# A change to a kernel

A Trainium2 kernel in raw Bass. Each change is traced through the code before it is run; then its result is given, and at the end why.

## The inputs

From the reference program:

~~~python
D_MODEL = 1024
BATCH = 1
SEQ = 512
DEPTH = 2
GRID_W = 64
NUM_MIXERS = 2
HEAD_DIM = 64
MIX_WIDTH = D_MODEL
A_HEADS = MIX_WIDTH // HEAD_DIM
A_WIN_ROWS = 8
A_WIN_COLS = 16
B_Q_HEADS = MIX_WIDTH // HEAD_DIM
B_KV_HEADS = 4
B_QBLK = 128
ROPE_THETA = 10000.0
ROPE_SECTION = HEAD_DIM // 2
PLE_DIM = 256
NORM_EPS = 1e-6
DEPTH_2 = 1
NSA_HEADS = 8
NSA_KV = 2
NSA_REP = NSA_HEADS // NSA_KV
RWKV_HEADS = 8
NSA_WIDTH = NSA_HEADS * HEAD_DIM
RWKV_WIDTH = RWKV_HEADS * HEAD_DIM
MIX_WIDTH_2 = NSA_WIDTH + RWKV_WIDTH
KV_WIDTH = NSA_KV * HEAD_DIM
ROPE_DIM = HEAD_DIM // 4
ROPE_THETA_2 = 500000.0
CMP_BLOCK = 32
CMP_STRIDE = 16
CMP_HIDDEN = 256
SEL_BLOCK = 64
SEL_TOPK = 8
WINDOW = 512
Q_BLOCK = 128
DECAY_RANK = 64
ICLR_RANK = 64
RWKV_SHIFT_WIDTH = 3 * RWKV_WIDTH + DECAY_RANK + ICLR_RANK
IN_SIZES = (NSA_WIDTH, KV_WIDTH, KV_WIDTH, KV_WIDTH, KV_WIDTH, KV_WIDTH, KV_WIDTH,
            3 * NSA_HEADS, NSA_WIDTH, RWKV_SHIFT_WIDTH, RWKV_WIDTH)
RMS_EPS = 1e-6
def setup_inputs(seed=0):
    out = dict(first_inputs(seed))
    for name, value in second_inputs(seed + 1).items():
        if name != "x":
            out[name + "_2"] = value
    return out
def setup_inputs(seed=0):
    import zlib
    import numpy as np
    out = dict(_drawn_inputs(seed))
    spreads = {}
    factors = {'norm_g': 5.456,
     'a_rpb': 6.865,
     'b_q_norm': 8.0,
     'b_k_norm': 8.0,
     'ple_norm_g': 12.869,
     'cmp_pos_k_2': 8.0,
     'cmp_w1_k_2': 3.064,
     'cmp_w2_k_2': 2.768,
     'cmp_pos_v_2': 5.071,
     'decay_up_2': 8.0,
     'k_k_2': 21.249,
     'gn_w_2': 2.815,
     'gn_b_2': 7.459}
    for name, (base, spread) in spreads.items():
        noise = np.random.default_rng([zlib.crc32(name.encode()), seed]).standard_normal(out[name].shape)
        drawn = base * np.exp(spread * noise) if base else spread * noise
        out[name] = __import__('jax').numpy.asarray(drawn.astype(out[name].dtype))
    for name, factor in factors.items():
        out[name] = (out[name] * factor).astype(out[name].dtype)
    return out
~~~

## The kernel

This version passes the check below. Parts that the changes do not touch are left out, as marked.

~~~python
import math
from contextlib import ExitStack
import numpy as np
import concourse.bass as bass
from concourse import mybir
F32 = mybir.dt.float32
F32R = mybir.dt.float32r
BF16 = mybir.dt.bfloat16
I32 = mybir.dt.int32
ALU = mybir.AluOpType
ACT = mybir.ActivationFunctionType
X = mybir.AxisListType.X
P = 128
D = 1024
T = 512
NT = T // P
KB = D // P
HD = 64
# ... lines 19 to 75 left out
def program(nc, A, out):
    ctx = ExitStack()
    with ctx:
# ... lines 79 to 90 left out
        hT = sb2("hT", [P, KB, T], (0, KB * T))
# ... lines 92 to 105 left out
        def C(name):
            o, n = CAT[name]
            return cst[:, o:o + n]
        def ap(base, dims, off=0):
            return bass.AP(base.tensor, base.offset + off, [list(base.ap[0])] + [list(d) for d in dims])
# ... lines 111 to 113 left out
        ident = C("ident")
# ... lines 115 to 133 left out
        halves, HI, splits = [], {}, []
# ... lines 135 to 170 left out
        for part in range(2):
# ... lines 172 to 193 left out
        def W3(name):
            n = HI[name]
            k, m = halves[n][1]
            return parts(high_slot(n)[:, 0:k * m], raw_slot(n)[:, 0:k * m], k)
        filled = sem("filled")
# ... lines 199 to 219 left out
        def S(name):
            if name not in made:
                made[name] = sem(name)
            return made[name]
        order, slot, J, who, nth, count = [], {}, {}, {}, {}, {"a": 0, "v": 0}
        def take(eng, key):
            eng.wait_ge(filled, J[key] + 1)
            return bank[slot[key]]
        given = {"a": 0, "v": 0}
        def give(ins, key):
            given[who[key]] += 1
            assert nth[key] == given[who[key]], (key, nth[key], given)
            ins.then_inc(drained[who[key]], 1)
        def evacuated(eng, key):
            eng.wait_ge(drained[who[key]], nth[key])
# ... lines 235 to 237 left out
        G = area(12288, 4096).rearrange("p (j t) -> p j t", j=8)
# ... lines 239 to 263 left out
        spB = area(27648, 256)
# ... lines 265 to 300 left out
        rF, kF, vF, Gr = four(0), four(2048), four(4096), four(6144)
# ... lines 302 to 306 left out
        sq = yF
# ... lines 308 to 341 left out
        def _(pe):
            def begin(key, consumer, apart=False):
                n = len(order)
                if n >= NBANK:
                    evacuated(pe, order[n - NBANK])
                order.append(key)
                if not apart:
                    opened.append(key)
                slot[key], who[key] = n % NBANK, consumer
                return bank[slot[key]]
            opened = []
            def end(ins, key=None):
                key = key or opened.pop(0)
                J[key] = len(J)
                count[who[key]] += 1
                nth[key] = count[who[key]]
                ins.then_inc(filled, 1)
            def mm(o, l, r, start, stop):
                return nc.tensor.matmul(o, l, r, start=start, stop=stop)
# ... lines 361 to 377 left out
            def three(o, left, right, start, stop):
                mm(o, left[0], right[0], start, False)
                mm(o, left[0], right[1], False, False)
                return mm(o, left[1], right[0], False, stop)
            def fm3(key, consumer, name, c0, act, ready=None, read=None):
                b = begin(key, consumer)
                w = W3(name)
                for k in range(KB):
                    if ready:
                        ready(k)
                    ins = three(b[:, :], [v[:, k, c0:c0 + P] for v in w], [v[:, k, :] for v in act], k == 0, k == KB - 1)
                    if read and k % 2 and k < KB - 1:
                        ins.then_inc(S(read), 1)
                end(ins)
            def tm3(key, consumer, w, i, c0, act, nk=KB, ready=None, m=256):
                b = begin(key, consumer)
                for k in range(nk):
                    if ready:
                        ready(k)
                    ins = three(b[:, 0:m], [v[:, k, i * P:(i + 1) * P] for v in act], [v[:, k, c0:c0 + m] for v in w],
                                k == 0, k == nk - 1)
                end(ins)
            def tail(jobs, tag):
                for i in range(3):
                    jobs(i)
# ... lines 403 to 416 stand in the diff
                return parts(hTf, low[tag], KB)
            def out_proj(tag, l):
                act = parts(o_high, hTf, KB)
                def ready(k):
                    pe.wait_ge(S("o_low"), 8 * l + k + 1)
                for n in range(4):
                    need3((tag, n))
                    def jobs(i):
                        tm3((tag, n, i), "v", W3((tag, n)), i, 0, act, ready=ready if (n, i) == (0, 0) else None)
                    if n < 3:
                        for i in range(NT):
                            jobs(i)
                    else:
                        tail(jobs, f"ple{l}")
                    used3((tag, n))
                    if n == 0:
                        pe.wait_ge(s_p[l], 16 * NT)
                        for k in range(2):
                            b = begin(("pT", l, k), "v")
                            for i in range(NT):
                                ins = nc.tensor.transpose(b[:, i * P:(i + 1) * P], p_tm[:, i, k * P:(k + 1) * P], ident)
                            end(ins)
            def ple(l, after):
                act = act3(f"ple{l}")
                pw = parts(pw_hi, pw_lo, 2)
                pT = tuple(rounded(v[:, :, :]) for v in (p_T, p_lo))
                for n in range(4):
                    need3(("PG", l, n))
# ... lines 445 to 455 stand in the diff
                        for i in range(NT):
                            jobs(i)
                    used3(("PG", l, n))
# ... lines 459 to 462 left out
            end(nc.tensor.transpose(b[:, 0:P], vrow[:, :], ident))
# ... lines 464 to 466 left out
            for n in AORD:
                need3(("A", n))
                if n == AORD[0]:
                    for i in range(NT):
                        def ready(k):
                            if k % 4 == 0:
                                pe.wait_ge(S("lo_norm0"), 2 * i + k // 4 + 1)
                        tm3(("Av", n, i), "a", W3(("A", n)), i, 0, act, ready=ready)
                        if i == 0:
                            turn("norm0", 3)
                elif n in range(8, 12):
                    for i in range(NT):
                        tm3(("Av", n, i), "a", W3(("A", n)), i, 0, act)
# ... lines 480 to 503 left out
            def pvA(j):
# ... lines 505 to 515 left out
                for kt, q, o in ((3, 448, 3 * P), (0, 0, 2 * P + 64)):
                    for e in range(2):
                        ins = mm(b[64 * e:64 * e + 64, q:q + 64], values(kt, 2 * j + e), ptA[:, j % 2, e, 1, o:o + 64],
                                 True, True)
                end(ins)
            def spreadA(j):
                pe.wait_ge(S("A_spread"), j + 1)
                b = begin(("AZ", j), "v")
                for t in range(3):
                    nc.tensor.transpose(b[:, 64 + t * P:64 + (t + 1) * P], hT[:, j, t * P:(t + 1) * P], ident)
                for q, o in ((448, 0), (0, 64)):
                    ins = mm(b[:, q:q + 64], hT[:, j, 3 * P:], ident[:, o:o + 64], True, True)
# ... lines 528 to 538 left out
            out_proj("AO", 0)
            ple(0, "norm1")
            act = act3("norm1")
# ... lines 542 to 548 stand in the diff
                else:
                    for s in range(2):
                        fm3(("B", n, s), "v", ("B", n), s * P, act)
                        if (n, s) == (9, 0):
                            for i in range(NT):
                                pe.wait_ge(S("B_rope_k"), i + 1)
                                b = begin(("BkT", i), "v")
                                for g in range(4):
                                    ins = nc.tensor.transpose(b[:, g * P:(g + 1) * P], kD[:, i, g * P:(g + 1) * P], ident)
                                end(ins)
                used3(("B", n))
            def turn_qB(i, hf):
                pe.wait_ge(S("B_rope"), i + 1)
                b = begin(("BqT", i, hf), "v")
                for q in range(4):
                    o = (4 * hf + q) * P
                    ins = nc.tensor.transpose(b[:, q * P:(q + 1) * P], qB[:, i, o:o + P], ident)
                end(ins)
            q_parts = [rounded(v[:, :, :]) for v in (qT, hT)]
            k_parts = [rounded(v[:, :, :]) for v in (kTB, kTB_lo)]
            def scoresB(s):
# ... lines 570 to 574 left out
                for i in (2 * (s % 2), 2 * (s % 2) + 1):
                    bs = [begin(("BS", 4 * s + 2 * (i % 2) + e), "a") for e in range(2)]
                    last = [None, None]
                    for a, c in ((0, 0), (0, 1), (1, 0)):
                        for e in range(2):
                            es = slice(64 * e, 64 * e + 64)
                            last[e] = mm(bs[e][:, :], q_parts[a][es, j, i * P:(i + 1) * P], k_parts[c][es, j // 2, :],
                                         (a, c) == (0, 0), a == 1)
                    for ins in last:
# ... lines 584 to 593 stand in the diff
                for m in range(4):
                    u = 4 * s + m
                    evacuated(pe, ("BS", u))
                    b = begin(("BT", u), "a")
                    for k in range(4):
                        ins = nc.tensor.transpose(b[:, k * P:(k + 1) * P], pB[u % 8][:, k * P:(k + 1) * P], ident)
# ... lines 600 to 606 stand in the diff
                        ins = mm(b[64 * e:64 * e + 64, 0:256], vB[:, k, g * 64:g * 64 + 64], ptB[:, s % 2, e, k, :],
                                 k == 0, k == 3)
                end(ins)
            for s in range(16 + 2):
                if s < 16:
                    scoresB(s)
                if s == 1:
                    for i in range(NT):
# ... lines 615 to 621 stand in the diff
            ple(1, None)
            for hf in range(2):
# ... lines 624 to 637 stand in the diff
                for i in range(NT):
                    tm3((key, i), "a", W3(name), i, 0, act2)
                used3(name)
# ... lines 641 to 645 left out
            fm3("bg", "a", "Cbg", 0, act2)
# ... lines 647 to 649 left out
            for ii in range(16):
                for n, name in enumerate(("W1K", "W1V")):
                    if ii % 8 == 0:
                        need((name, ii // 8))
                    ins = mm(b[64 * n:64 * n + 64, 0:256], fl[:, n, ii * 64:ii * 64 + 64], W((name, ii // 8))[:, ii % 8, :],
                             ii == 0, ii == 15)
                if ii == 7:
                    evacuated(pe, "bg")
                    bt = begin("bgT", "a")
                    for i in range(NT):
                        turned_gates = nc.tensor.transpose(bt[:, i * 24:i * 24 + 24], thC[0:24, 0, i * P:(i + 1) * P],
                                                           ident[0:24, 0:24])
# ... lines 662 to 728 left out
            def scoresN(s):
                bs = []
# ... lines 731 to 777 left out
            def project(ss):
                for s in ss:
                    name = ("R", s // 2)
                    if s % 2 == 0:
                        need3(name)
                    fm3(("R", s), "a", name, (s % 2) * P, act2)
                    if s % 2 or s == 12:
                        used3(name)
            def head_sums(key, src):
                b = begin(key, "v")
                for i in range(NT):
                    for j in range(4):
# ... lines 790 to 795 stand in the diff
                    o = (4 * i + j) * P
                    ins = nc.tensor.transpose(b[:, i * P:(i + 1) * P], bx[:, o:o + P], ident)
                end(ins)
            project([12, 4, 5])
            pe.wait_ge(S("R_twd"), 1)
            for j in range(4):
                bs = [begin((key, j), "a") for key in ("W", "A_")]
                for e in range(2):
                    es = slice(64 * e, 64 * e + 64)
                    end(mm(bs[e][:, :], wa[es, j * P:(j + 1) * P], wdad[es, :], True, True))
            project([6, 7, 0, 1])
            pe.wait_ge(S("R_sq"), 4)
            head_sums("ks", sq)
            project([2, 3])
            pe.wait_ge(S("R_kx"), 1)
            for j in range(4):
                spread("kb", j)
            project([8, 9, 10, 11])
            for s in range(4):
                if s % 2 == 0:
                    need3(("Rg", s // 2))
# ... lines 817 to 825 stand in the diff
                    evacuated(pe, (k, key[1]))
                b = begin(key, consumer)
                for h in range(8):
                    for cs in halves_c:
                        ins = mm(b[cs, h * CH:h * CH + CH], left[cs, h, :], right[cs, h, :], True, True)
                end(ins)
            def grams(i):
                for jj in range(2):
                    if i == 0:
                        pe.wait_ge(S("R_ops"), 2 * jj + 2)
                    bs = [begin(("gr", i, jj, e), "v") for e in range(2)]
                    ins = [None, None]
                    for jo in range(2):
                        j = 2 * jj + jo
                        for c in range(2):
                            t0 = i * P + CH * c
                            for m, src in enumerate((aF, iP)):
                                o = 256 * jo + P * m
                                for e in range(2):
                                    es = slice(64 * e, 64 * e + 64)
                                    ins[e] = mm(bs[e][halves_c[c], o:o + P].rearrange("p (a t) -> p a t", a=2),
# ... lines 847 to 849 left out
                bs = [begin(("gd", i, e), "v") for e in range(2)]
# ... lines 851 to 870 left out
            def state_maps(i):
                evacuated(pe, ("HG", i, 1))
                bs = [begin(("rm", i, c), "v") for c in range(2)]
# ... lines 874 to 881 left out
            def state_adds(i):
                bs = [begin(("Bm", i, c), "a") for c in range(2)]
# ... lines 884 to 893 left out
            def own_outputs(i):
                bs = [begin(("Y1", i, c), "a") for c in range(2)]
# ... lines 896 to 948 left out
            def out_part(half, n, i, pieces=4):
# ... lines 950 to 958 left out
                for k in range(k0, k0 + pieces):
                    ins = mm(b[:, :], src[:, k, i * P:(i + 1) * P], w[:, k, :], k == 0, k == 3)
# ... lines 961 to 963 left out
            def mean_job(i):
                evacuated(pe, ("Y2", i))
                b = begin(("gm", i), "v")
                end(mm(b[:, :].rearrange("p (j t) -> p j t", j=4), C("headmean"), yF[:, :, i * P:(i + 1) * P], True, True))
            def square_job(i):
                pe.wait_ge(S("R_gsq"), i + 1)
                b = begin(("gs", i), "v")
                for j in range(4):
                    ins = mm(b[:, 2 * j:2 * j + 2], sqg[:, j * P:(j + 1) * P], C("heads"), True, True)
                end(ins)
            def spread_job(i):
                pe.wait_ge(S("R_gx"), i + 1)
                b = begin(("gb", i), "v")
                for j in range(4):
                    ins = nc.tensor.transpose(b[:, j * P:(j + 1) * P], bxg[:, j * P:(j + 1) * P], ident)
                end(ins)
# ... lines 980 to 994 stand in the diff
            product(("D4", 0), "a", mA2, mD2)
            product(("A4", 0), "a", mD2, mA2)
# ... lines 997 to 1070 left out
        def _(act):
# ... lines 1072 to 1082 left out
            def square(tag, i, col, junk=junk):
# ... lines 1084 to 1089 left out
                act.sem_inc(S("ss_" + tag), 1)
# ... lines 1091 to 1095 left out
            def high(upto):
                while split[0] < len(splits) and splits[split[0]] <= upto:
                    n = splits[split[0]]
                    act.wait_ge(raw_loaded[n % NRAW], 16 * (n // NRAW + 1))
                    if split[0] >= NHI:
                        act.wait_ge(filled, half_last[splits[split[0] - NHI]] + 1)
                    m = halves[n][1][0] * halves[n][1][1]
                    nc.scalar.activation(rounded(high_slot(n)[:, 0:m]), raw_slot(n)[:, 0:m], ACT.Copy).then_inc(s_whi, 1)
                    split[0] += 1
            def high_half(tag, i, hf):
                evacuated(act, (tag, i, hf))
                nc.scalar.activation(rounded(tile_of(hTf, tag, i, hf)), tile_of(low[tag], tag, i, hf), ACT.Copy)\
                  .then_inc(S("hi_" + tag), 1)
# ... lines 1109 to 1111 left out
            def head(tag, first, drain):
                high_tile(tag, 1)
                drain(0)
                high_tile(tag, 2)
                high(first + 1)
                drain(1)
                high_tile(tag, 3)
                drain(2)
                drain(3)
# ... lines 1121 to 1145 left out
            for n in AORD[1:]:
# ... lines 1147 to 1160 left out
                else:
                    for s in range(2):
                        k = 2 * (n - 12) + s
                        b = take(act, ("A", n, s))
                        if k >= 2:
                            act.wait_ge(drained["v"], nth[("A", 12 + (k - 2) // 2, (k - 2) % 2)])
# ... lines 1167 to 1179 left out
            def ptA_copy(j):
                for u in range(4 * j, 4 * j + 3):
                    key = ("AT", u)
                    b = take(act, key)
                    if j >= 2:
                        act.wait_ge(filled, J[("AO_", j - 2)] + 1)
# ... lines 1186 to 1198 left out
            def ple(l, tag, col, after):
# ... lines 1200 to 1211 left out
                def drain(n, i):
# ... lines 1213 to 1215 left out
                    if u >= 4:
                        act.wait_ge(drained["v"], nth[("PP", l, (u - 4) // 4, (u - 4) % 4)])
                    give(nc.scalar.activation(thp[:, u % 4, :], b[:, 0:256], ACT.Tanh, scale=0.5), key)
                head(f"ple{l}", HI[("PG", l, 0)], lambda i: drain(0, i))
# ... lines 1220 to 1226 left out
                    high_tile("norm1", 0)
# ... lines 1228 to 1252 left out
            head("norm1", HI[("B", 0)], lambda i: drain_B(0, i))
            for n in range(1, 10):
# ... lines 1255 to 1258 left out
                else:
                    for s in range(2):
                        k = 2 * (n - 6) + s
                        b = take(act, ("B", n, s))
                        if k >= 2:
                            act.wait_ge(drained["v"], nth[("B", 6 + (k - 2) // 2, (k - 2) % 2)])
# ... lines 1265 to 1271 left out
            for s in range(16 + 2):
                if s < 16:
                    for u in range(4 * s, 4 * s + 4):
# ... lines 1275 to 1277 left out
                        if u >= 8:
                            act.wait_ge(filled, J[("BT", u - 8)] + 1)
# ... lines 1280 to 1285 left out
                if 1 <= s < 17:
                    for m in range(4):
                        key = ("BT", 4 * (s - 1) + m)
                        b = take(act, key)
                        if s >= 3:
                            act.wait_ge(filled, J[("BO_", s - 3)] + 1)
# ... lines 1292 to 1382 left out
            for s in range(NSTEP + 1):
                if s < NSTEP:
                    for m in range(4):
# ... lines 1386 to 1391 left out
                        if u >= 8:
                            act.wait_ge(filled, J[("NT", u - 8)] + 1)
# ... lines 1394 to 1398 left out
                if s >= 1:
                    for m in range(4):
# ... lines 1401 to 1404 left out
                        if s >= 3:
                            act.wait_ge(filled, J[("NO", s - 3)] + 1)
                        give(copy(ptN[:, (s - 1) % 2, m, 0:w], b[:, 0:w]), key)
                if s == 7:
                    high(HI[("R", 6)])
                if s == 9:
                    high(HI[("R", 2)])
            evacuated(act, ("NO", NSTEP - 1))
            act.wait_ge(S("R_rawzero"), 1)
            def fetch(ss):
                for s in ss:
# ... lines 1416 to 1423 stand in the diff
            fetch([12])
            act.wait_ge(S("R_mix"), 1)
            nc.scalar.activation(wdad[0:64, :], wdad[0:64, :], ACT.Tanh).then_inc(S("R_twd"), 1)
# ... lines 1427 to 1436 left out
            for j in range(4):
                act.wait_ge(S("R_kkraw"), j + 1)
                nc.scalar.activation(sq[:, j, :], kk[:, j, :], ACT.Square).then_inc(S("R_sq"), 1)
            fetch([0, 1])
            for j in range(4):
                act.wait_ge(S("R_cum"), j + 1)
                nc.scalar.activation(iP[:, j, :], cum[:, j, :], ACT.Exp, scale=-1.0).then_inc(S("R_P"), 1)
# ... lines 1444 to 1450 stand in the diff
                b = take(act, key)
                give(copy(dst, b[:, :].rearrange("p (h t) -> p h t", h=8)), key)
            def square_out(i):
# ... lines 1454 to 1502 left out
        def _(dve):
# ... lines 1504 to 1508 left out
            TT, TS, STT = nc.vector.tensor_tensor, nc.vector.tensor_scalar, nc.vector.scalar_tensor_tensor
# ... lines 1510 to 1531 left out
            def scale_tile(tag, col, i):
                y = rstd_tile(tag, col, i)
                if i >= 2:
                    dve.wait_ge(filled, J[(tag, i - 2, 1)] + 1)
# ... lines 1536 to 1550 left out
            def low_half(tag, i, hf, n):
                dve.wait_ge(S("hi_" + tag), n)
# ... lines 1553 to 1591 left out
            nc.vector.tensor_copy(identb[:, :], ident).then_inc(S("bf16_constants"), 1)
            nc.vector.tensor_copy(causalb[:, :], C("causal")).then_inc(S("bf16_constants"), 1)
            dve.wait_ge(S("bias_edge"), 4)
            def frontA(j):
                for u in range(4 * j, 4 * j + 4):
# ... lines 1597 to 1600 left out
                    if j >= 2:
                        dve.wait_ge(filled, J[("AT", u - 8)] + 1)
# ... lines 1603 to 1616 left out
            def last_copyA(j):
                key = ("AT", 4 * j + 3)
                b = take(dve, key)
                if j >= 2:
                    dve.wait_ge(filled, J[("AO_", j - 2)] + 1)
# ... lines 1622 to 1645 left out
            def ple(l, tag, col, after):
# ... lines 1647 to 1657 left out
                def add(n, i):
# ... lines 1659 to 1665 left out
                    STT(xs, tp[:, u % 2, :], 0.5, xs, ALU.mult, ALU.add).then_inc(S("x_ple"), 1)
# ... lines 1667 to 1678 left out
            gain_tile("norm1", 2)
            gain_tile("norm1", 3)
            low_tile3("norm1")
# ... lines 1682 to 1723 left out
            def gates_B(k):
                key = ("B", 6 + k // 2, k % 2)
                b = take(dve, key)
                dve.wait_ge(S("B_tanh"), k + 1)
                give(STT(G[:, k, :], th[:, k % 2, :], 1.0, b[:, :], ALU.add, ALU.mult), key)
            turned_B = [0]
            def low_turned(key, dst, high):
# ... lines 1731 to 1733 left out
                give(TT(rounded(dst), b[:, :].rearrange("p (j t) -> p j t", j=4), read_back(high), ALU.subtract), key)
            def low_qB(i, hf):
                at = (slice(None), slice(4 * hf, 4 * hf + 4), slice(i * P, (i + 1) * P))
                low_turned(("BqT", i, hf), hT[at], qT[at])
            rope_n = [0]
            for i in range(NT):
# ... lines 1740 to 1743 left out
                if i == NT - 1:
                    for t in range(NT):
                        ts = slice(t * P, (t + 1) * P)
                        low_turned(("BkT", t), kTB_lo[:, :, ts], kTB[:, :, ts])
# ... lines 1748 to 1766 stand in the diff
                    if u >= 8:
                        evacuated(dve, ("BS", u - 8))
                    nc.vector.tensor_reduce(stat[:, 128 + u % 8:129 + u % 8], b[:, :], X, ALU.max, negate=True)\
                        .then_inc(S("B_max"), 1)
# ... lines 1771 to 1787 stand in the diff
                    last(i)
                    if i:
                        times_gain(i - 1)
# ... lines 1791 to 1794 left out
                dve.sem_inc(S("fin_rstd"), 1)
# ... lines 1796 to 1807 left out
            ple(1, "BO", 12, final_norm)
# ... lines 1809 to 1844 left out
            for n, (src, dst) in enumerate(((q2, q2r), (kd, kd))):
                src, dst = src[:, 0], dst[:, 0]
                def part(v, o):
# ... lines 1848 to 1851 left out
                TT(r4[0], part(src, 0), tabs("cos2"), ALU.mult).then_inc(S("C_rt"), 1)
                TT(r4[1], part(src, 8), tabs("sin2"), ALU.mult).then_inc(S("C_rt"), 1)
                TT(r4[2], part(src, 8), tabs("cos2"), ALU.mult).then_inc(S("C_rt"), 1)
                TT(r4[3], part(src, 0), tabs("sin2"), ALU.mult).then_inc(S("C_rt"), 1)
                dve.wait_ge(S("C_rt"), 4 * n + 4)
                TT(part(dst, 0), r4[0], r4[1], ALU.subtract).then_inc(S("C_rope"), 1)
                TT(part(dst, 8), r4[2], r4[3], ALU.add).then_inc(S("C_rope"), 1)
# ... lines 1859 to 1882 left out
            dve.sem_inc(S("C_cmp"), 4)
# ... lines 1884 to 1886 left out
            def softmax_c(i):
                if i >= 2:
                    dve.wait_ge(filled, J[("ct", i - 2)] + 1)
# ... lines 1890 to 1947 left out
            dsts = [rF[:, j, :] for j in range(4)] + [kF[:, j, :] for j in range(4)] + [vF[:, j, :] for j in range(4)] + [wdad]
            TS(stat[:, 576:584], vec[:, V0["w0"]:V0["w0"] + 8], 0.5, None, ALU.mult).then_inc(S("R_half"), 1)
            def mix(ss):
                for s in ss:
                    m = RORD.index(s)
                    dve.wait_ge(S("R_dif"), m + 1)
                    STT(dsts[s], dif[:, m % 2, :], vcol("mu", s), raw[:, m % 3, 1:513], ALU.mult, ALU.add)\
                        .then_inc(S("R_mix"), 1)
            mix([12, 4, 5])
            for j in range(4):
                evacuated(dve, ("W", j))
                link(TS(lw[:, j, :], lw[:, j, :], -LOGC / 2, -LOGC / 2, ALU.mult, ALU.add))
                link(nc.vector.tensor_tensor_scan(cum[:, j, :], C("chunk"), lw[:, j, :], 0.0, ALU.mult, ALU.add))
                TT(lw[:, j, :], cum[:, j, :], lw[:, j, :], ALU.subtract).then_inc(S("R_cum"), 1)
            mix([6, 7])
            dve.wait_ge(S("R_mix"), 5)
            for j in range(4):
# ... lines 1965 to 1981 stand in the diff
                b = take(dve, key)
                give(TT(kk[:, j, :], kk[:, j, :], b[:, :], ALU.mult), key)
            evacuated(dve, ("kb", 3))
            dve.wait_ge(S("R_P"), 12)
            dve.wait_ge(S("R_mix"), 9)
            for j in range(4):
                link(TT(aF[:, j, :], aF[:, j, :], kk[:, j, :], ALU.mult))
                TT(aF[:, j, :], aF[:, j, :], iP[:, j, :], ALU.mult).then_inc(S("R_ar"), 1)
                STT(sq[:, j, :], rF[:, j, :], vcol("rk", j), kF[:, j, :], ALU.mult, ALU.mult).then_inc(S("R_rk"), 1)
                nc.vector.tensor_copy(PC[:, j, :], ap(cum[:, j, :], [(CH, 8)], CH - 1)).then_inc(S("R_ar"), 1)
                dve.wait_ge(S("R_ar"), 2 * j + 2)
# ... lines 1993 to 2002 stand in the diff
                def tiles(v):
                    return v.rearrange("p (i t) -> p i t", i=NT)
                if j < 3:
                    dve.wait_ge(S("R_rows_read"), j + 1)
                else:
                    dve.wait_ge(filled, J[("rg", 3)] + 1)
                STT(AR[:, j, :, 0, :], tiles(kk[:, j, :]), -1.0, tiles(lw[:, j, :]), ALU.mult, ALU.mult).then_inc(S("R_ar"), 1)
                TT(AR[:, j, :, 1, :], tiles(rF[:, j, :]), tiles(cum[:, j, :]), ALU.mult).then_inc(S("R_ar"), 1)
                dve.wait_ge(S("R_ar"), 8 + 2 * j + 2)
                dve.sem_inc(S("R_ops"), 1)
# ... lines 2013 to 2030 left out
            def centre(i):
# ... lines 2032 to 2036 left out
                dve.sem_inc(S("R_centred"), 1)
# ... lines 2038 to 2045 left out
            def finish(i):
# ... lines 2047 to 2052 left out
                for j in range(4):
                    ts = slice(i * P, (i + 1) * P)
# ... lines 2055 to 2059 left out
            def gate(i):
                dve.wait_ge(S("R_y"), 4 * i + 4)
                ts = slice(i * P, (i + 1) * P)
                STT(mixB[:, :, ts], yF[:, :, ts], 0.5, Gr[:, :, ts], ALU.mult, ALU.mult).then_inc(S("R_done"), 1)
            def masks(i):
                for jj in range(2):
                    for e in range(2):
# ... lines 2067 to 2069 left out
                        TT(ap(AE[:, h0, :], [(256, 2), (CH, 2), (1, CH)]), ap(b[:, :], [(256, 2), (0, 2), (1, CH)]),
                           ap(C("a16e16"), [(0, 2), (CH, 2), (1, CH)]), ALU.mult).then_inc(S("R_gram"), 1)
# ... lines 2072 to 2079 left out
                TT(Qa[:, :, :], mA, ap(C("ident64"), [(0, 8), (1, CH)]), ALU.add).then_inc(S("R_q1"), 1)
# ... lines 2081 to 2104 left out
            def norm_out(i):
# ... lines 2106 to 2108 left out
                STT(x[:, i, :], x[:, i, :], y, gb2[:, :], ALU.mult, ALU.mult).then_inc(S("out_ready"), 1)
            masks(0)
            dve.wait_ge(S("R_mix"), 13)
# ... lines 2112 to 2118 stand in the diff
            plus(("Q3", 0), Qa, Qb, ("Q2", 0))
            plus(("Q4", 0), Qb, Qa, ("Q3", 0))
            add_half(0, 1, 0)
# ... lines 2122 to 2167 left out
        def _(pool):
# ... lines 2169 to 2175 left out
            def lower(n0, n1=None):
                for n in range(n0, (n0 if n1 is None else n1) + 1):
                    if n in splits:
                        pool.wait_ge(s_whi, splits.index(n) + 1)
                        m = halves[n][1][0] * halves[n][1][1]
                        for o in range(0, m, m // 4):
                            r = raw_slot(n)[:, o:o + m // 4]
                            nc.gpsimd.tensor_tensor(rounded(r), r, read_back(high_slot(n)[:, o:o + m // 4]), ALU.subtract)\
                                .then_inc(s_wlo, 1)
            def low_half(tag, i, hf, n):
                pool.wait_ge(S("hi_" + tag), n)
# ... lines 2187 to 2249 left out
            for l in range(2):
# ... lines 2251 to 2267 left out
                lower(a, HI[("PG", l, 0)])
                low_tiles(f"ple{l}")
                if l == 0:
                    lower(HI[("PG", 0, 1)], HI[("B", 0)])
                    low_tiles("norm1")
                    lower(HI[("B", 1)], HI[("BO", 1)])
                else:
                    lower(HI[("PG", 1, 1)], HI["Ckv"])
                    for hf, i in ((0, 0), (0, 3), (1, 0)):
                        low_half("norm2", i, hf, 4 * hf + i + 1)
                    lower(HI["Csel"])
            nc.gpsimd.memset(kcz[:, :, :, :], 0.0).then_inc(S("C_clear"), 1)
            nc.gpsimd.memset(vcz[:, :, :, :], 0.0).then_inc(S("C_clear"), 1)
            lower(HI[("Cq", 0)])
            nc.gpsimd.memset(kz[:, :, :, :, :], 0.0).then_inc(S("C_clear"), 1)
            lower(HI[("Cq", 1)], HI[("Cog", 1)])
# ... lines 2284 to 2297 stand in the diff
            pool.dma_start(gb2[:, :], bass.AP(A["final_g_2"].tensor, 0, [[0, P], [1, D]])).then_inc(s_gb[1], 16)
        @block.sync
        def _(sp):
# ... lines 2301 to 2303 left out
            for n, (src, (k, m)) in enumerate(halves):
# ... lines 2305 to 2307 left out
                if n >= NRAW:
                    sp.wait_ge(filled, half_last[n - NRAW] + 1)
# ... lines 2310 to 2320 left out
            sp.wait_ge(filled, half_last[HI[("Rg", 1)]] + 1)
# ... lines 2322 to 2351 left out
~~~

## The check

Each version is built for the chip and then run in the instruction-level simulator with its race detector on. The run must end, and the outputs must be finite and agree with the reference within bounds. A version can fail by a data race, a semaphore race, a deadlock, NaN or inf, wrong values, a read of memory that it has not written, or a refusal by the build. The simulator fills memory that was never written with NaN and refuses most reads of bytes that still belong to an earlier tile. The race detector takes semaphore waits and drains, with what follows from them, as order. Queue order serves between TensorE's matmuls and transposes, except in the row-tile case below; on another engine it does not order a compute instruction's write after an earlier compute instruction's read, whatever the distance. It also counts as data races, when nothing orders them, two engines on one PSUM bank and 32-partition quadrant, reads included; two matmuls from different row tiles of one tiling mode into one bank and quadrant; and two Pool instructions in which different Q7 cores both read or both write the same 16 partitions, the cores being counted from each operand's start partition. A wait on an engine's compute instruction covers its earlier compute instructions. Most reads of SBUF or PSUM bytes last written under another tensor's name are refused, padding included.

## Change 1, to the kernel above

~~~diff
--- before.py
+++ after.py
@@ -403,14 +403,25 @@
                 turn(tag, 0)
                 jobs(3)
                 turn(tag, 1)
-            def head(tag, jobs):
+            def head(tag, name, key, act, behind=None):
+                w = W3(name)
                 for i in range(NT):
-                    def ready(k):
+                    ts = slice(i * P, (i + 1) * P)
+                    b = begin(key + (i,), "a")
+                    for k in range(KB):
+                        if k % 4 == 0:
+                            pe.wait_ge(S("hi_" + tag), 2 * i + k // 4 + 1)
+                        for part in w:
+                            mm(b[:, 0:256], act[0][:, k, ts], part[:, k, :], k == 0 and part is w[0], False)
+                    for k in range(KB):
                         if k % 4 == 0 and i < 3:
                             pe.wait_ge(S("lo_" + tag), 2 * i + k // 4 + 1)
                         elif k % 4 == 0:
                             pe.wait_ge(S("lo3_" + tag), k // 4 + 1)
-                    jobs(i, ready)
+                        ins = mm(b[:, 0:256], act[1][:, k, ts], w[0][:, k, :], False, k == KB - 1)
+                    end(ins)
+                    if behind:
+                        behind(i)
                     if i < 2:
                         turn(tag, i + 2)
             def act3(tag):
@@ -445,11 +456,13 @@
                     if n == 0:
                         evacuated(pe, ("pT", l, 1))
                         pe.wait_ge(S("pw_low"), l + 1)
-                    def jobs(i, ready=None):
-                        tm3(("PG", l, n, i), "a", W3(("PG", l, n)), i, 0, act, ready=ready)
+                    def embed(i):
                         tm3(("PP", l, n, i), "v", pw, i, 256 * n, pT, nk=2)
+                    def jobs(i):
+                        tm3(("PG", l, n, i), "a", W3(("PG", l, n)), i, 0, act)
+                        embed(i)
                     if n == 0:
-                        head(f"ple{l}", jobs)
+                        head(f"ple{l}", ("PG", l, 0), ("PG", l, 0), act, embed)
                     elif n == 3 and after:
                         tail(jobs, after)
                     else:
@@ -542,7 +555,7 @@
             for n in range(10):
                 need3(("B", n))
                 if n == 0:
-                    head("norm1", lambda i, ready: tm3(("B", 0, i), "a", W3(("B", 0)), i, 0, act, ready=ready))
+                    head("norm1", ("B", 0), ("B", 0), act)
                 elif n < 6:
                     for i in range(NT):
                         tm3(("B", n, i), "a", W3(("B", n)), i, 0, act)
@@ -584,10 +597,17 @@
                         end(ins)
             def spreadB(s):
                 pe.wait_ge(S("B_spread"), s + 1)
-                b = begin(("BZ", s), "v")
+                b = begin(("BO_", s - 1), "v")
                 for m in range(2):
-                    ins = nc.tensor.transpose(b[:, m * P:(m + 1) * P], spB[:, m * P:(m + 1) * P], ident)
-                end(ins)
+                    ins = nc.tensor.transpose(b[:, 256 + m * P:256 + (m + 1) * P], spB[:, m * P:(m + 1) * P], ident)
+                ins.then_inc(S("B_turned"), 1)
+                if s == 0:
+                    J[("BO_", -1)] = len(J)
+                    count["v"] += 1
+                    nth[("BO_", -1)] = count["v"]
+                    opened.pop(0)
+                    pe.sem_inc(filled, 1)
+                return b
             for i in range(NT):
                 turn_qB(i, 0)
             def transB(s):
@@ -600,7 +620,7 @@
                     end(ins)
             def pvB(s):
                 evacuated(pe, ("BT", 4 * s + 3))
-                b = begin(("BO_", s), "v")
+                b = spread_bank if s < 15 else begin(("BO_", s), "v")
                 g = s // 4
                 for k in range(4):
                     for e in range(2):
@@ -615,7 +635,7 @@
                         turn_qB(i, 1)
                 if 1 <= s < 17:
                     transB(s - 1)
-                    spreadB(s - 1)
+                    spread_bank = spreadB(s - 1)
                 if s >= 2:
                     pvB(s - 2)
             out_proj("BO", 1)
@@ -624,14 +644,23 @@
                 for i in range(NT):
                     pe.wait_ge(S("xn_norm2"), i + 1)
                     turn_half("norm2", i, hf, xn4[:, i, :])
-            def ready2(k):
-                if k % 4 == 0:
-                    pe.wait_ge(S("lo_norm2"), (2, 3)[k // 4])
-                    pe.wait_ge(S("lo3_norm2"), (2, 5)[k // 4])
             act2 = act3("norm2")
             need3("Ckv")
+            w = W3("Ckv")
+            bs = [begin(("kvc", n), "v") for n in range(2)]
+            for k in range(KB):
+                if k % 4 == 0:
+                    pe.wait_ge(S("hi_norm2"), k + 4)
+                for n in range(2):
+                    for part in w:
+                        mm(bs[n][:, :], part[:, k, n * P:n * P + P], act2[0][:, k, :], k == 0 and part is w[0], False)
             for n in range(2):
-                fm3(("kvc", n), "v", "Ckv", n * P, act2, ready2 if n == 0 else None)
+                for k in range(KB):
+                    if n == 0 and k % 4 == 0:
+                        pe.wait_ge(S("lo_norm2"), (2, 3)[k // 4])
+                        pe.wait_ge(S("lo3_norm2"), (2, 5)[k // 4])
+                    ins = mm(bs[n][:, :], w[0][:, k, n * P:n * P + P], act2[1][:, k, :], False, k == KB - 1)
+                end(ins)
             used3("Ckv")
             def tokens(name, key):
                 need3(name)
@@ -790,6 +819,9 @@
                         c = (4 * i + j) * 2
                         ins = mm(b[:, c:c + 2], src[:, j, i * P:(i + 1) * P], C("heads"), True, True)
                 end(ins)
+            def bonus_sums(j):
+                b = begin(("bb", j), "v")
+                end(mm(b[:, :], C("headmean"), sq[:, j, :], True, True))
             def spread(key, j):
                 b = begin((key, j), "v")
                 for i in range(NT):
@@ -817,9 +849,6 @@
                 fm3(("rg", s), "v", ("Rg", s // 2), (s % 2) * P, act2, read="R_rows_read" if s == 3 else None)
                 if s % 2:
                     used3(("Rg", s // 2))
-                if s == 1:
-                    pe.wait_ge(S("R_rk"), 4)
-                    head_sums("bs", sq)
             halves_c = (slice(0, CH), slice(CH, P))
             def product(key, consumer, left, right, after=()):
                 for k in after:
@@ -980,15 +1009,15 @@
             grams(0)
             token_major(0)
             out_part(0, 0, 0, 3)
-            pe.wait_ge(S("R_bx"), 1)
-            spread("bb", 0)
+            pe.wait_ge(S("R_rk"), 4)
+            bonus_sums(0)
             values(0)
-            spread("bb", 1)
+            bonus_sums(1)
             evacuated(pe, ("gd", 0, 1))
             product(("A2", 0), "a", mD, mA)
             product(("D2", 0), "a", mA, mD)
-            spread("bb", 2)
-            spread("bb", 3)
+            bonus_sums(2)
+            bonus_sums(3)
             out_part(0, 0, 0, 1)
             pe.wait_ge(S("R_q1"), 1)
             product(("Q2", 0), "v", mD2, Qa, ("D2",))
@@ -1416,8 +1445,8 @@
                     key = ("R", s)
                     b = take(act, key)
                     m = RORD.index(s)
-                    if s % 2 == 0:
-                        high(HI[("R", s // 2)] + 1)
+                    if s % 2 or s == 12:
+                        high(HI[("R", s // 2)] + 2)
                     if m >= 3:
                         act.wait_ge(S("R_mix"), m - 2)
                     give(copy(raw[:, m % 3, 1:513], b[:, :]), key)
@@ -1444,7 +1473,6 @@
                 nc.scalar.activation(lw[:, j, :], lw[:, j, :], ACT.Exp).then_inc(S("R_P"), 1)
                 nc.scalar.activation(cum[:, j, :], cum[:, j, :], ACT.Exp).then_inc(S("R_P"), 1)
             fetch([2, 3, 8, 9, 10, 11])
-            high(HI[("Rg", 1)])
             tanhs([("rg", 0), ("rg", 1)], "R_tanh")
             tanhs([("rg", 2), ("rg", 3)], "R_tanh", 2)
             def move(key, dst):
@@ -1748,19 +1776,21 @@
                 gates_B(2 * i + 1)
             for i in range(NT):
                 low_qB(i, 0)
-            def scaleB(s):
-                key = ("BZ", s)
-                g = G[:, s // 2, 256 * (s % 2):256 * (s % 2) + 256]
-                b = take(dve, key)
-                give(TT(g, g, b[:, 0:256], ALU.mult), key)
-                evacuated(dve, key)
+            def gates_pair(s):
+                return G[:, s // 2, 256 * (s % 2):256 * (s % 2) + 256]
             def outB(s):
                 key = ("BO_", s)
-                ts = slice(256 * (s % 2), 256 * (s % 2) + 256)
                 b = take(dve, key)
-                give(STT(hT[:, s // 2, ts], b[:, 0:256], 0.5, G[:, s // 2, ts], ALU.mult, ALU.mult), key)
+                if s >= 0:
+                    evacuated(dve, ("BO_", s - 1))
+                    o = hT[:, s // 2, 256 * (s % 2):256 * (s % 2) + 256]
+                    ins = STT(o, b[:, 0:256], 0.5, gates_pair(s), ALU.mult, ALU.mult)
+                if s < 15:
+                    g = gates_pair(s + 1)
+                    ins = TT(g, g, b[:, 256:512], ALU.mult)
+                give(ins, key)
             for s in range(16):
-                if s >= 3:
+                if s >= 2:
                     outB(s - 3)
                 for u in range(4 * s, 4 * s + 4):
                     b = take(dve, ("BS", u))
@@ -1771,17 +1801,15 @@
                 if s == 1:
                     for i in range(NT):
                         low_qB(i, 1)
+                evacuated(dve, ("BS", 4 * s + 3))
                 if s:
-                    scaleB(s - 1)
-                evacuated(dve, ("BS", 4 * s + 3))
+                    dve.wait_ge(S("B_turned"), s)
                 c = 136 + 4 * (s % 2)
                 link(nc.vector.reciprocal(stat[:, c + 8:c + 12], stat[:, c:c + 4]))
                 nc.vector.tensor_copy(spB.rearrange("p (m d) -> p m d", d=64), ap(stat[:, c + 8:c + 12], [(1, 4), (0, 64)]))\
                     .then_inc(S("B_spread"), 1)
-            outB(13)
-            scaleB(15)
-            outB(14)
-            outB(15)
+            for s in (13, 14, 15):
+                outB(s)
             def final_norm(last):
                 dve.wait_ge(s_gb[0], 16)
                 for i in range(NT):
@@ -1965,17 +1993,21 @@
                 TS(kk[:, j, :], kF[:, j, :], vcol("kk", j), None, ALU.mult).then_inc(S("R_kkraw"), 1)
             dve.wait_ge(S("R_kkraw"), 4)
             mix([0, 1])
-            for j in range(4):
+            def rates(j):
                 evacuated(dve, ("A_", j))
                 link(TS(aF[:, j, :], aF[:, j, :], 0.5, 0.5, ALU.mult, ALU.add))
                 link(TS(ka, aF[:, j, :], -1.0, vcol("ka", j), ALU.add, ALU.mult))
                 link(STT(kF[:, j, :], ka, 1.0, kF[:, j, :], ALU.add, ALU.mult))
+            rates(0)
+            rates(1)
             b = take(dve, "ks")
             give(TS(stat[:, 448:480], b[:, 0:32], 1e-24, None, ALU.max), "ks")
             evacuated(dve, "ks")
             rsqrt(stat[:, 480:512], stat[:, 448:480], stat[:, 512:544])
             bx3 = bx.rearrange("p (s d) -> p s d", d=64)
             nc.vector.tensor_copy(bx3, ap(stat[:, 480:512], [(1, 32), (0, 64)])).then_inc(S("R_kx"), 1)
+            rates(2)
+            rates(3)
             mix([2, 3])
             for j in range(4):
                 key = ("kb", j)
@@ -1993,10 +2025,6 @@
                 TT(iP[:, j, :], kF[:, j, :], iP[:, j, :], ALU.mult).then_inc(S("R_kap"), 1)
                 mix([8 + j])
             gatesC([("rg", 0), ("rg", 1)], "R_tanh", Gr)
-            b = take(dve, "bs")
-            give(nc.vector.tensor_copy(bx3, ap(b[:, 0:32], [(1, 32), (0, 64)])), "bs")
-            evacuated(dve, "bs")
-            dve.sem_inc(S("R_bx"), 1)
             gatesC([("rg", 2)], "R_tanh", Gr, 2)
             dve.wait_ge(S("R_kap"), 4)
             for j in range(4):
@@ -2112,7 +2140,7 @@
             for j in range(4):
                 key = ("bb", j)
                 b = take(dve, key)
-                give(TT(rF[:, j, :], vF[:, j, :], b[:, :], ALU.mult), key)
+                give(STT(rF[:, j, :], b[:, :], float(HD), vF[:, j, :], ALU.mult, ALU.mult), key)
             add_half(0, 0, 0)
             dve.wait_ge(S("R_q1"), 1)
             plus(("Q2", 0), Qb, Qa)
@@ -2284,14 +2312,13 @@
             pool.wait_ge(S("N_probs"), 4 * NSTEP)
             lower(HI[("R", 6)], HI[("R", 2)])
             for m, s in enumerate(RORD):
-                if s % 2 == 0 and s != 12:
-                    lower(HI[("R", s // 2)] + 1)
+                if s % 2 or s == 12:
+                    lower(HI[("R", s // 2)] + 2)
                 evacuated(pool, ("R", s))
                 if m >= 2:
                     pool.wait_ge(S("R_mix"), m - 1)
                 nc.gpsimd.tensor_tensor(dif[:, m % 2, :], raw[:, m % 3, 0:512], raw[:, m % 3, 1:513], ALU.subtract)\
                     .then_inc(S("R_dif"), 1)
-            lower(HI[("Rg", 1)])
             pool.wait_ge(S("R_ar"), 16)
             for i in range(NT):
                 pool.wait_ge(s_x[i], 32)
~~~

### Trace

1. The hunks, in diff order.
 - `head`: per tile, 16 high-activation matmuls and then 8 low ones into one bank; waits on `hi_`, `lo_`, `lo3_`; `behind` runs after `end`.
 - `ple` and the `norm1` call: new arguments, with `embed` split out.
 - `spreadB`: the transposes go into columns 256:512 of bank `("BO_", s-1)`; new semaphore `B_turned`; for s=0, hand bookkeeping and `pe.sem_inc(filled, 1)`.
 - `pvB` and its loop: reuse `spread_bank`.
 - `kvc`: two banks open, waits on `hi_norm2`.
 - `bonus_sums`: replaces the `bs` sums and the `bb` spreads; `R_bx` goes.
 - ACT `fetch` and Pool: weight splitting one step earlier (`+2`).
 - DVE: `outB` absorbs `scaleB`; `spB` is guarded by `B_turned`; `rates` is split around `ks`; `bb` becomes an STT with 64.

2. `head`. Do the products and flags still match `three`? The old ones were act0·w0, act0·w1 and act1·w0. The new loops issue act0 with both parts, then act1 with `w[0]`. Start is set only for k=0 with `w[0]`, stop for k=7. For i=0 the high waits are 1 and 2, for i=2 they are 5 and 6, for i=3 they are 7 and 8; `high_half` increments once per half. ACT's `head` issues tiles 1, 2, 3 in order. The low waits keep their old values. `end` precedes `behind(i)`, so PG still ends before PP. This closes.

3. `kvc`. Is `k + 4` the right count? k=0 waits for 4 and k=4 for 8. Pool's `low_half("norm2", i, hf, 4 * hf + i + 1)` shows a half-major order, so 4 covers k 0..3 for all tiles. Both keys are begun in order and `end` pops them in order, kvc0 then kvc1. The groups lie in different banks, so neither start flag clears the other's bits.

4. Bank sharing in B. At loop s, `spreadB(s-1)` opens BO_(s-2) and `pvB(s-2)` uses that bank: s=2 gives BO_0, s=16 gives BO_14, and s=17 has `pvB(15)` open its own. Does the start flag at k=0 destroy columns 256:512? The Trainium skill's PSUM page says such a matmul clears bits over the bank but leaves data, so the transposes survive. The next group does not touch those columns. This is sound.

5. DVE side. BO_s carries the transposes of spread s+1, and `outB(s)` multiplies `gates_pair(s + 1)` by them. `outB(-1)` runs at s=2 and scales pair 0; `outB(0)` at s=3 waits for BO_-1's drain, then reads pair 0. `outB(15)` skips the second multiply. The v order on PE is BqT hf 0, BqT hf 1, BO_-1, BO_0; DVE gives them in the same order, so the assertion holds.
 `spB` at trip s is overwritten after `B_turned` reaches s, which the second transpose of `spreadB(s-1)` supplies. Trip 0 needs none and trip 15 waits for 15.

6. Could the banks deadlock? Steady trips use 4 BS, 4 BT and 1 BO. If the ring has eight banks, BO waits for the trip's first BS, and the last BT of the next trip waits for this BO. DVE drains that BO at the start of that next trip, after PE has already filled it. No cycle results.

7. The s=0 bookkeeping. Is the count on `filled` still in order? The lines are `ins.then_inc(S("B_turned"), 1)`, then `J[("BO_", -1)] = len(J)` and `pe.sem_inc(filled, 1)`. Every other visible increment of `filled` is attached to a matmul or transpose through `end`. This one stands alone in the PE stream.
 Just before it PE issues, for trip 1, `transB(0)`: BT 0..3, each attached to `filled`; then `pe.wait_ge(S("B_spread"), 1)`, the wait in `begin`, and two transposes.
 Let BT 3 own value N. ACT takes BT 3 with `filled` ≥ N. Attached increments from BT 0, 1 and 2 bring it to N-1. The Nth can come from BT 3's last transpose or from the loose increment.

8. Does anything hold the loose increment behind BT 3? `B_spread` ≥ 1 comes from DVE's trip 0, which needs BS 3, not BT 3. The wait in `begin` concerns a bank a whole ring earlier: with eight banks the order is BqT(0..3,1), BT 0..3, BO_-1, so it is BqT(0,1). Nothing waits on `B_turned` in PE.
 The Trainium skill's PSUM page states that a sequencer increment after a matmul is not a completion signal, since the sequencer waits only for earlier work to be dispatched. The kernel treats `sem_inc` accordingly where lines are visible: the removed `evacuated(dve, "bs")` preceded `dve.sem_inc(S("R_bx"), 1)`, and `dve.wait_ge(S("R_ar"), ...)` precedes the `R_ops` increment. Here no such wait stands.
 DVE's read of BO_-1 is itself guarded by `B_turned` ≥ 1 at trip 1, but ACT's wait on BT 3 has no such guard. So different increments can meet that wait.

9. `bonus_sums`. `headmean` averages over 64 channels and the STT multiplies by `float(HD)`, restoring the sum. The PSUM input is `b` and `vF` is in SBUF, which is a legal pair. `R_rk` ≥ 4 orders the sq writes and rF reads before `filled`, and `sq` is `yF`; the visible later matmuls that lead to new yF values come after these reads in PE's queue. The v order loses only `bs` on both sides.

10. Weights. ACT at s=12 reaches R3, at 5 R0, at 7 R1, at 1 R4, at 3 R5, at 9 Rg0 and at 11 Rg1; Pool's `lower` names the same seven. Each `high` follows `take` of the last bank of the weight two places before the one it splits, so a two-slot ring is free by then. The slot counts are left out.

11. `rates`. Tiles 0, 1 run before `ks` and 2, 3 after. `ka` reuse goes through `link`, and `R_kkraw` was waited for before kF changes. This closes too.

12. Weighing. Data flow, bank contents and consumer order are coherent. The remaining fault is the unattached increment of `filled`, which can overtake BT 3's own and satisfy its wait. The forecast is a semaphore race; the data race on BT 3's bank would be its consequence. The doubt is whether the simulator treats that PE instruction as ordered behind the transposes.

Verdict before the run: it fails with a semaphore race (chance of passing: 36 in 100).

### Result

The version failed with a semaphore race.

~~~text
SemaphoreRace: PE (I-3625) increments semaphore 100:filled from 251 to 252 and is not ordered after Activation (I-10187)'s wait for it >= 245, which can be met by PE (I-3584) (incremented it to 245) and also by this update: on hardware the wait may pass after either.
~~~

## Trying a fix

Steps 7 and 8 found it: the loose `pe.sem_inc(filled, 1)` is I-3625's 251 to 252. BT 3 owns 251; recounting back, 245 is `("BqT", 1, 1)`, likely ACT's copy. The last transpose must carry this increment; `B_turned` then starts one spread later.

~~~diff
--- before.py
+++ after.py
@@ -601,11 +601,8 @@
                 for m in range(2):
                     ins = nc.tensor.transpose(b[:, 256 + m * P:256 + (m + 1) * P], spB[:, m * P:(m + 1) * P], ident)
-                ins.then_inc(S("B_turned"), 1)
                 if s == 0:
-                    J[("BO_", -1)] = len(J)
-                    count["v"] += 1
-                    nth[("BO_", -1)] = count["v"]
-                    opened.pop(0)
-                    pe.sem_inc(filled, 1)
+                    end(ins)
+                else:
+                    ins.then_inc(S("B_turned"), 1)
                 return b
             for i in range(NT):
@@ -1803,6 +1800,8 @@
                         low_qB(i, 1)
                 evacuated(dve, ("BS", 4 * s + 3))
-                if s:
-                    dve.wait_ge(S("B_turned"), s)
+                if s == 1:
+                    dve.wait_ge(filled, J[("BO_", -1)] + 1)
+                elif s:
+                    dve.wait_ge(S("B_turned"), s - 1)
                 c = 136 + 4 * (s % 2)
                 link(nc.vector.reciprocal(stat[:, c + 8:c + 12], stat[:, c:c + 4]))
~~~

`end(ins)` pops the same key and gives the same J and nth, but its increment completes behind the earlier matmuls' increments. Trip 1 of DVE guards `spB` by `filled`; trips 2 to 15 wait for 1 to 14, supplied by `spreadB(1)` to `spreadB(14)`. No wait now counts an increment that is missing. The main doubt is a later fault in the left-out weight or norm lines, hidden by this early stop. Chance of passing: 76 in 100.

The patched version passed the check.

The run confirms that the race on `filled` is gone and that none the check can see lay behind it, left-out weight lines included; the patched version was not run on a chip. The patch cures the fault and gives up no part of the change. "The last transpose must carry this increment" is too strong: `pe.wait_ge(S("B_turned"), 1)` before the lone increment would also order it. That 245 is ACT's copy of `("BqT", 1, 1)` rests on left-out lines.

## Why change 1 failed

The deciding rule is in the message: an increment that a wait did not count races with it when the wait can also be met by it and it is ordered neither after the wait nor after the increments that the wait counted. The Trainium skill's PSUM page gives the reason on the chip: a sequencer semaphore op waits only for dispatch, not completion, of earlier work. By that page a chip could be harmed: ACT may read a bank whose transpose is in flight (not run).

Before the change, `spreadB` closed with `end(ins)`, so its increment of `filled` rode on the last transpose and came after those of all earlier banks.

The trace in hindsight. The forecast was right. Steps 7 and 8 decided it: the loose `filled` increment, with only BqT(0,1) held by the ring wait. They followed BT 3, while the message reports an earlier value; BT 3 is exposed by the same gap.

The result settles the doubt in step 12: the checker does not treat that PE increment as ordered behind the transposes. The first exposed value also fits the eight banks that steps 6 and 8 assumed. Step 9 rested on the name `headmean`, and step 10 on left-out slot counts; the patched version leaves both parts as they were, and it passed.

To carry over. When a change raises a counting semaphore by a standalone `sem_inc` on PE instead of on the producing transpose or matmul, check every earlier value of that semaphore whose waiter is not already ordered before the increment. The increment is still safe for such a waiter if it is ordered after the increments that the waiter counted.
